# A change to a kernel

A Trainium2 kernel in Tile. Each change is traced through the code before it is run; then its result is given, and at the end why.

## The inputs

From the reference program:

~~~python
D_MODEL = 2048
BATCH = 1
SEQ = 512
DEPTH = 2
N_HEADS_MLA = 8
QK_NOPE_DIM = 128
QK_ROPE_DIM = 64
V_HEAD_DIM = 128
Q_LORA_RANK = 512
KV_LORA_RANK = 256
D_MLA = N_HEADS_MLA * V_HEAD_DIM
ROPE_THETA = 10000.0
Q_BLOCK = 128
POOL_WINDOWS = (2, 4, 8, 16)
N_POOL_GROUPS = 4
POOL_GROUP_DIM = 128
D_POOL = N_POOL_GROUPS * POOL_GROUP_DIM
N_CONV_HEADS = 4
CONV_HEAD_DIM = 128
D_CONV = N_CONV_HEADS * CONV_HEAD_DIM
CONV_WIDTH = 3
D_MIX = D_MLA + D_POOL + D_CONV
SPLIT_SIZES = (Q_LORA_RANK, KV_LORA_RANK, QK_ROPE_DIM, D_MLA, D_POOL, D_POOL, D_CONV, D_CONV, D_CONV, D_CONV)
D_IN_PROJ = sum(SPLIT_SIZES)
LN_EPS = 1e-5
RMS_EPS = 1e-6
DEEPNORM_ALPHA = (2 * DEPTH) ** 0.25
DEEPNORM_BETA = (8 * DEPTH) ** -0.25
DEPTH_2 = 1
D_MIX_2 = D_MODEL
WIDTH_A = D_MIX_2 // 2
WIDTH_B = D_MIX_2 - WIDTH_A
CHUNK = 128
HEADS_A = 8
DH_A = WIDTH_A // HEADS_A
HEADS_B = 16
DH_B = WIDTH_B // HEADS_B
EPS = 1e-6
D_IN = sum(SPLIT_SIZES_2)
_drawn_inputs = setup_inputs
def setup_inputs(seed=0):
    out = dict(first_inputs(seed))
    for name, value in second_inputs(seed + 1).items():
        if name != "x":
            out[name + "_2"] = value
    return out
def setup_inputs(seed=0):
    import zlib
    import numpy as np
    out = dict(_drawn_inputs(seed))
    spreads = {}
    factors = {'emb_ln_g': 4.664,
     'emb_ln_b': 4.542,
     'q_norm_g': 8.0,
     'kv_norm_g': 8.0,
     'pool_scale': 3.975,
     'b_out': 39.936,
     'ln_g': 3.599,
     'ln_b': 3.256,
     'b_ada_2': 15.752,
     'ln_v_b_2': 64.0,
     'norm_g_2': 2.765,
     'ln_v_g_2': 6.971,
     'b_s_2': 6.475}
    for name, (base, spread) in spreads.items():
        noise = np.random.default_rng([zlib.crc32(name.encode()), seed]).standard_normal(out[name].shape)
        drawn = base * np.exp(spread * noise) if base else spread * noise
        out[name] = __import__('jax').numpy.asarray(drawn.astype(out[name].dtype))
    for name, factor in factors.items():
        out[name] = (out[name] * factor).astype(out[name].dtype)
    return out
~~~

## The kernel

This version passes the check below. Parts that the changes do not touch are left out, as marked.

~~~python
import math
from contextlib import ExitStack
import concourse.bass as bass
import concourse.tile as tile
from concourse import mybir
from concourse.masks import make_identity
from concourse._compat import with_exitstack
F32 = mybir.dt.float32
F32R = mybir.dt.float32r
I32 = mybir.dt.int32
AF = mybir.ActivationFunctionType
ALU = mybir.AluOpType
ADD, SUB, MUL, MAX, MIN = ALU.add, ALU.subtract, ALU.mult, ALU.max, ALU.min
P = 128
S_LEN = 512
D = 2048
KD = D // P
TB = S_LEN // P
DEPTH = 2
ALPHA = (2 * DEPTH) ** 0.25
MLA_SCALE = (128 + 64) ** -0.5
NEG = -1.0e30
LN_EPS = 1e-5
RMS_EPS = 1e-6
OUT_JOINT = 2
PACE_MLA = (3.0, 2.0, 2.0)
PACE_FOX = (2.5, 1.5, 1.5)
PACE_LN = ((14.0, 4.0), (7.0, 1.5))
PACE_LN2 = ((24.0, 4.0), (14.0, 1.0))
PACE_ADA = 14.0
WINDOWS = (2, 4, 8, 16)
PTJ = 384
PTN = 4 * PTJ + P
def f32(ap):
    return ap.bitcast(F32)
@with_exitstack
def tile_model(ctx: ExitStack, tc: tile.TileContext, a: dict, out: bass.AP, stop=None):
    nc = tc.nc
    ctx.enter_context(tc.manual_schedule(engines={mybir.EngineType.PE}))
    V, S, G, T, Y = nc.vector, nc.scalar, nc.gpsimd, nc.tensor, nc.sync
    pool = ctx.enter_context(tc.tile_pool(name="sb", bufs=1))
    psum = ctx.enter_context(tc.tile_pool(name="ps", bufs=2, space=bass.MemoryType.PSUM))
    dram = ctx.enter_context(tc.tile_pool(name="dr", bufs=1, space=bass.MemoryType.DRAM))
    def sb(shape, tag, dtype=F32, bufs=1):
        return pool.tile(shape, dtype, tag=tag, name=tag, bufs=bufs)
    def ps(tag, shape=(P, 512)):
        return psum.tile(list(shape), F32, tag=tag, name=tag, bufs=2)
# ... lines 48 to 58 left out
    HI = sb([P, KD, S_LEN], "HI", F32R)
    LO = sb([P, KD, S_LEN], "LO", F32R)
    MZ = sb([P, KD, S_LEN], "MZ")
    res_d = dram.tile([S_LEN, D], F32, name="res_d")
    mod_d = dram.tile([3, D], F32, name="mod_d")
    fr_d = dram.tile([16, S_LEN], F32, name="fr_d")
    def z_block(tb):
        return MZ[:, 4 * tb:4 * tb + 4, :].rearrange("p k n -> p (k n)")
    def rows_of(tb):
        return slice(tb * P, (tb + 1) * P)
    def cols_of(nf):
        return slice(nf * 512, (nf + 1) * 512)
    def bcast(row_ap, tag, width=D, into=None):
        t = sb([P, width], tag) if into is None else into
        Y.dma_start(t, row_ap.partition_broadcast(P))
        return t
    def split(hi, lo, src):
        S.copy(hi, src)
        V.tensor_tensor(lo, src, f32(hi), op=SUB)
    def tmp(shape=(P, 512), dtype=F32):
        return sb(list(shape), "tmp", dtype, bufs=2)
    clock = [0.0]
    live = []
    class Side:
        def __init__(self, gen, delay):
            self.gen, self.due, self.done = gen, clock[0] + delay, False
        def step(self):
            d = next(self.gen, None)
            if d is None:
                self.done = True
                live.remove(self)
            else:
                self.due = clock[0] + d
    def spawn(gen, delay=0.0):
        side = Side(gen, delay)
        live.append(side)
        return side
    def tick(units=1.0):
        clock[0] += units
        for side in list(live):
            while not side.done and side.due <= clock[0]:
                side.step()
    def finish(side):
        while not side.done:
            side.step()
    raw_tags = ["wr"]
    raw_next = [0]
    def raw_tile():
        raw_next[0] += 1
        return sb([P, 1024], raw_tags[raw_next[0] % len(raw_tags)], bufs=2)
    def wslots():
        return sb([P, 512], "wh", F32R, bufs=4), sb([P, 512], "wl", F32R, bufs=4)
    def wsplit(raw, k, c):
        n = min(k, 512 // c)
        parts = []
        for k0 in range(0, k, n):
            hi, lo = wslots()
            split(hi[:, 0:n * c], lo[:, 0:n * c], raw[:, k0 * c:(k0 + n) * c])
            parts += [(hi[:, j * c:(j + 1) * c], lo[:, j * c:(j + 1) * c]) for j in range(n)]
        return parts
    def load_half(w, half, c0, width=P):
        raw = raw_tile()
        Y.dma_start(raw[:, 0:8 * width].rearrange("p (k c) -> p k c", c=width),
                    w[half * 1024:(half + 1) * 1024, c0:c0 + width].rearrange("(k p) c -> p k c", p=P))
        return raw
    def load_cols(w, c0, rev=False):
        parts = {}
        for half in ((1, 0) if rev else (0, 1)):
            p = wsplit(load_half(w, half, c0), 8, P)
            for j in range(8):
                parts[8 * half + j] = p[j]
        return parts
    def load_dest(w, c0, half, dest):
        raw = load_half(w, half, c0)
        hi, lo = dest[0][half], dest[1][half]
        for q in range(2):
            c = slice(q * 512, (q + 1) * 512)
            split(hi[:, c], lo[:, c], raw[:, c])
        return {8 * half + j: (hi[:, j * P:(j + 1) * P], lo[:, j * P:(j + 1) * P]) for j in range(8)}
    def load_stacked(w, c0, width, gap, tags):
        parts = {}
        n = gap + width
        for half in range(2):
            raw = load_half(w, half, c0, width)[:, 0:8 * width].rearrange("p (k c) -> p k c", c=width)
            t = sb([P, 1024], tags[half], F32R)
            if gap > width:
                zero = tmp([P, 512])
                V.memset(zero[:, 0:8 * n], 0.0)
                V.tensor_copy(t[:, 0:8 * n], zero[:, 0:8 * n])
            t = t[:, 0:8 * n].rearrange("p (k c) -> p k c", c=n)
            split(t[:, :, 0:width], t[:, :, gap:n], raw)
            for j in range(8):
                parts[8 * half + j] = t[:, j, :]
        return parts
    def load_rows(w, r0, c0, c=512):
        raw = raw_tile()
        Y.dma_start(raw[:, 0:2 * c].rearrange("p (k c) -> p k c", k=2),
                    w[r0:r0 + 256, c0:c0 + c].rearrange("(k p) c -> p k c", p=P))
        return wsplit(raw, 2, c)
    def mm3(dst, lh, ll, rh, rl, start, stop_):
        T.matmul(dst, lhsT=lh, rhs=rh, start=start, stop=False)
        T.matmul(dst, lhsT=lh, rhs=rl, start=False, stop=False)
        T.matmul(dst, lhsT=ll, rhs=rh, start=False, stop=stop_)
    def proj_span(acc, parts, t0, t1, rev=False, need=None):
        ks = list(range(8, 16)) + list(range(8)) if rev else list(range(KD))
        for k in ks:
            if need is not None:
                need(k)
            mm3(acc[:, t0:t1], *parts[k], HI[:, k, t0:t1], LO[:, k, t0:t1], k == ks[0], k == ks[-1])
            tick((t1 - t0) / 512)
    def stacked_span(acc, parts, t0, t1, need=None):
        for k in range(KD):
            if need is not None:
                need(k)
            m = parts[k].shape[1]
            T.matmul(acc[0:m, t0:t1], lhsT=parts[k], rhs=HI[:, k, t0:t1], start=k == 0, stop=False)
            T.matmul(acc[0:m, t0:t1], lhsT=parts[k], rhs=LO[:, k, t0:t1], start=False, stop=k == KD - 1)
            tick((t1 - t0) / 768)
    def proj(w, c0, rev=False):
        acc = ps("acc")
        proj_span(acc, load_cols(w, c0, rev), 0, S_LEN, rev)
        return acc
    def gate2(dst, acc):
        t = tmp()
        S.activation(t, acc, AF.Tanh, scale=0.5)
        V.scalar_tensor_tensor(out=dst, in0=t, scalar=1.0, in1=acc, op0=ADD, op1=MUL)
    def rsqrt(dst, src, mul, eps):
        n = dst.shape[1]
        t = sb([P, 4], "rsq", bufs=2)
        V.tensor_scalar(t[:, 0:n], in0=src, scalar1=mul, scalar2=eps, op0=MUL, op1=ADD)
        G.tensor_tensor(dst, t[:, 0:n], mhalf[:, 0:n], op=ALU.pow)
    def new_stats():
        return sb([P, 4, 6], "stats", bufs=4)
    def to_features(tbs, norm, gcol, bcol, keep, lead, pace, count):
        tok = slice(tbs[0] * P, tbs[0] * P + 256)
        for tb in tbs:
            norm(tb)
        yield lead
        for b in range(8):
            c = 2 * b
            tp = ps("pt", (P, 2, 256))
            for ci in range(2):
                for t, tb in enumerate(tbs):
                    T.transpose(tp[:, ci, t * P:(t + 1) * P], z_block(tb)[:, (c + ci) * P:(c + ci + 1) * P], ident)
            x = tmp([P, 2, 256])
            for ci in range(2):
                g, o = gcol(c + ci), bcol(c + ci)
                if b % 2:
                    S.activation(x[:, ci, :], tp[:, ci, :], AF.Identity, scale=g, bias=o)
                else:
                    V.tensor_scalar(x[:, ci, :], in0=tp[:, ci, :], scalar1=g, scalar2=o, op0=MUL, op1=ADD)
            split(HI[:, c:c + 2, tok], LO[:, c:c + 2, tok], x)
            count[0] += 1
            yield pace
        if keep:
            for tb in tbs:
                yield 8.0
                Y.dma_start(res_d[rows_of(tb), :], z_block(tb))
    def normalise(tb, stats):
        z = z_block(tb)
        mv = sb([P, 2], "mv", bufs=4)
        V.bn_aggr(mv, stats)
        rstd = sb([P, 1], "rstd", bufs=4)
        rsqrt(rstd, mv[:, 1:2], 1.0, LN_EPS)
        for nf in range(4):
            p = z[:, cols_of(nf)]
            V.tensor_scalar(p, in0=p, scalar1=mv[:, 0:1], scalar2=rstd, op0=SUB, op1=MUL)
# ... lines 226 to 240 left out
        V.reduce_sum(s1, ss, axis=mybir.AxisListType.X)
# ... lines 242 to 249 left out
    for tb in range(2):
        for h in range(2):
            c = slice(h * 1024, (h + 1) * 1024)
            Y.dma_start(z_block(tb)[:, c], a["x"][0, rows_of(tb), c])
    Y.dma_start(cst, a["consts"])
    def vectors(srcs, tag):
        vrow = tmp()
        n = 0
        for src in srcs:
            Y.dma_start(vrow[n:n + src.shape[0], 0:P], src)
            n += src.shape[0]
        vps = ps("at")
        T.transpose(vps[:, 0:n], vrow[0:n, 0:P], ident[0:n, 0:n])
        v = sb([P, n], tag)
        V.tensor_copy(v, vps[:, 0:n])
        return v
    def col(v, n):
        return lambda k: v[:, n + k:n + k + 1]
    def rows128(x):
        return x.rearrange("l (k p) -> (l k) p", p=P)
# ... lines 270 to 274 left out
    V.tensor_scalar(vec[:, 12:20], in0=vec[:, 12:20], scalar1=0.5, scalar2=None, op0=MUL)
    cond = sb([P, 16], "cond")
    S.activation(cond, vec[:, 44:60], AF.Tanh, scale=0.5)
    V.scalar_tensor_tensor(out=cond, in0=cond, scalar=1.0, in1=vec[:, 44:60], op0=ADD, op1=MUL)
    V.tensor_scalar(cond, in0=cond, scalar1=0.5, scalar2=None, op0=MUL)
    for tb in range(2, TB):
        Y.dma_start(z_block(tb), a["x"][0, rows_of(tb), :])
    def emb_norm(tb):
        st = new_stats()
        for nf in range(4):
            V.bn_stats(st[:, nf, :], z_block(tb)[:, cols_of(nf)])
        normalise(tb, st)
    half_count = [[0], [0]]
    halves = [spawn(to_features((0, 1), emb_norm, col(emb_v, 0), col(emb_v, 16), True, 100.0, 0.5, half_count[0])),
              spawn(to_features((2, 3), emb_norm, col(emb_v, 0), col(emb_v, 16), True, 5.0, 1.5, half_count[1]), 4.0)]
    halves[0].step()
    def qg(l, k):
        return vec[:, l * 4 + k:l * 4 + k + 1]
    def kvg(l, k):
        return vec[:, 8 + l * 2 + k:9 + l * 2 + k]
    def psc(l, k):
        return vec[:, 12 + l * 4 + k:13 + l * 4 + k]
    def cw(l, w, k):
        return vec[:, 20 + l * 12 + w * 4 + k:21 + l * 12 + w * 4 + k]
    rc = sb([P, 512], "rc")
    rsn = sb([P, 512], "rs")
    def rotary_tables():
        w = sb([P, 3, 528], "pt")
# ... lines 303 to 306 left out
        V.tensor_scalar(ang, in0=ang, scalar1=cst[:, 0:1], scalar2=None, op0=MUL)
# ... lines 308 to 310 left out
        c2 = math.floor((two_pi - c1) * 2.0 ** 20) / 2.0 ** 20
        c3 = two_pi - c1 - c2
        lim = 3.1415925
        for dst, quarter in ((rsn, 0.0), (rc, 0.25)):
            V.tensor_scalar(k_, in0=ang, scalar1=1.0 / two_pi, scalar2=quarter, op0=MUL, op1=ADD)
            V.tensor_scalar(k_, in0=k_, scalar1=magic, scalar2=None, op0=ADD)
            V.tensor_scalar(k_, in0=k_, scalar1=magic, scalar2=None, op0=SUB)
            V.scalar_tensor_tensor(out=r_, in0=k_, scalar=-c1, in1=ang, op0=MUL, op1=ADD)
            V.scalar_tensor_tensor(out=r_, in0=k_, scalar=-c2, in1=r_, op0=MUL, op1=ADD)
            V.scalar_tensor_tensor(out=r_, in0=k_, scalar=-c3, in1=r_, op0=MUL, op1=ADD)
            if quarter:
                V.tensor_scalar(r_, in0=r_, scalar1=math.pi / 2, scalar2=None, op0=ADD)
            V.tensor_scalar(r_, in0=r_, scalar1=lim, scalar2=-lim, op0=MIN, op1=MAX)
            S.activation(dst, r_, AF.Sin)
        V.tensor_scalar(rsn, in0=rsn, scalar1=cst[:, 1:2], scalar2=None, op0=MUL)
    def ada_steps(pace):
        w = a["w_ada_2"][0]
        for j in range(12):
            acc = sb([P, 512], "ada")
            for kk in range(8):
                t = raw_tile().rearrange("p (k c) -> p k c", k=2)
                Y.dma_start(t, w[kk * 256:(kk + 1) * 256, j * 512:(j + 1) * 512].rearrange("(k p) c -> p k c", p=P))
                for k2 in range(2):
                    k = 2 * kk + k2
                    if k == 0:
                        V.tensor_scalar(acc, in0=t[:, 0, :], scalar1=cond[:, 0:1], scalar2=None, op0=MUL)
                    else:
                        V.scalar_tensor_tensor(out=acc, in0=t[:, k2, :], scalar=cond[:, k:k + 1], in1=acc,
                                               op0=MUL, op1=ADD)
                yield pace
            row = ps("at")
            T.matmul(row[0:1, :], lhsT=ones[:, 0:1], rhs=acc, start=True, stop=True)
            rb = tmp()
            Y.dma_start(rb[0:1, :], a["b_ada_2"][:, j * 512:(j + 1) * 512])
            V.tensor_tensor(rb[0:1, :], row[0:1, :], rb[0:1, :], op=ADD)
            if 4 <= j < 8:
                ng = tmp()
                Y.dma_start(ng[0:1, :], a["norm_g_2"][:, (j - 4) * 512:(j - 3) * 512])
                V.scalar_tensor_tensor(out=rb[0:1, :], in0=rb[0:1, :], scalar=1.0, in1=ng[0:1, :],
                                       op0=ADD, op1=MUL)
            Y.dma_start(mod_d[j // 4:j // 4 + 1, (j % 4) * 512:(j % 4 + 1) * 512], rb[0:1, :])
        yield 0.0
    def softmax_block(s, n, mx, scale):
        nb = sb([P, 1], "nb", bufs=2)
        V.tensor_scalar(nb, in0=mx, scalar1=-1.0, scalar2=1.0 if scale is None else scale, op0=MUL, op1=MUL)
        sm = sb([P, 1], "sm", bufs=2)
        S.activation(s[:, 0:n], s[:, 0:n], AF.Exp, bias=nb, scale=1.0 if scale is None else scale, accum_out=sm)
        V.reciprocal(sm, sm)
        G.tensor_scalar(s[:, 0:n], in0=s[:, 0:n], scalar1=sm, scalar2=1.0, op0=MUL, op1=MUL)
    def transpose_probs(pth, s, i):
        tp = ps("pt", (P, 4, P))
        for j in range(i + 1):
            T.transpose(tp[:, j, :], s[:, j * P:(j + 1) * P], ident)
        n = (i + 1) * PTJ
        o = i * P
        hi = pth[:, o:o + n].rearrange("p (j c) -> p j c", c=PTJ)[:, :, 0:P]
        o += PTN - 2 * P
        lo = pth[:, o:o + n].rearrange("p (j c) -> p j c", c=PTJ)[:, :, 2 * P:3 * P]
        split(hi, lo, tp[:, 0:i + 1, :])
    def probs_t(pth, j):
        o = j * (PTJ + P)
        n = (TB - j) * P
        return pth[:, o:o + n], pth[:, PTN + o:PTN + o + n]
    def heads_pair(scores, values, d1, d2, dpv):
        prev = None
        pths = {}
        for b in range(9):
            if b < 8:
                h, i = divmod(b, 4)
                if i == 0:
                    pths[h] = sb([P, 2 * PTN], "pt", F32R)
                s = scores(h, i)
                yield d1
            else:
                yield d1
            if prev is not None:
                ph, pi, ps_ = prev
                transpose_probs(pths[ph], ps_, pi)
                yield d2
                if pi == 3:
                    yield dpv
                    values(ph, pths[ph])
            if b < 8:
                prev = (h, i, s)
    def rope(acc):
        x = tmp()
        t = tmp()
        S.copy(x, acc)
        for q in range(4):
            s_, d_ = slice(32 * (q ^ 1), 32 * (q ^ 1) + 32), slice(32 * q, 32 * q + 32)
            V.tensor_tensor(t[d_, :], x[s_, :], rsn[s_, :], op=MUL)
        V.tensor_tensor(x, x, rc, op=MUL)
        V.tensor_tensor(x, x, t, op=ADD)
        return x
    def token_sums(sq, dst):
        for tb in range(TB):
            T.matmul(dst[:, tb:tb + 1], lhsT=sq[:, rows_of(tb)], rhs=ones[:, 0:1], start=True, stop=True)
    def q_tail(sqa, rq):
        yield 4.0
        rp = ps("at")
        token_sums(sqa, rp)
        rsqrt(rq, rp[:, 0:4], 1.0 / 512, RMS_EPS)
        V.tensor_scalar(rq, in0=rq, scalar1=MLA_SCALE, scalar2=None, op0=MUL)
    def kv_tail(sqa, raw, kv):
        yield 4.0
        rp = ps("at")
        token_sums(sqa, rp)
        rk = sb([P, 4], "rk")
        rsqrt(rk, rp[:, 0:4], 1.0 / 256, RMS_EPS)
        dg = tmp([P, 4, P])
        for tb in range(TB):
            V.tensor_scalar(dg[:, tb, :], in0=ident, scalar1=rk[:, tb:tb + 1], scalar2=None, op0=MUL)
        yield 6.0
        rb = ps("at")
        for tb in range(TB):
            T.matmul(rb[:, rows_of(tb)], lhsT=ones, rhs=dg[:, tb, :], start=True, stop=True)
        for c in range(2):
            V.tensor_tensor(raw[:, c, :], raw[:, c, :], rb, op=MUL)
        split(kv[:, 0], kv[:, 1], raw)
    def first_tiles(loads, spans):
        accs = [ps(t) for t in ("acc", "acc", "at")]
        for (t0, t1), half in (((0, 256), 0), ((256, 512), 1)):
            def need(k, half=half):
                while half_count[half][0] < min(8, k // 2 + 3):
                    halves[half].step()
            for acc, parts, span in zip(accs, loads, spans):
                span(acc, parts, t0, t1, need=need)
        while half_count[1][0] < 8:
            halves[1].step()
        return accs
    def extra_dests():
        d1 = ([sb([P, 1024], "m1", F32R, bufs=2) for _ in range(2)], [sb([P, 1024], "m2", F32R, bufs=2) for _ in range(2)])
        t = sb([P, 2048], "l3", F32R)
        d2 = ([t[:, 0:1024], t[:, 1024:2048]], [sb([P, 1024], "kr", F32R), sb([P, 1024], "q1", F32R)])
        return d1, d2
    def mla_latents(l, loads):
        w = a["w_in"][l]
        first = first_tiles(loads, (proj_span,) * 3)
        qh = sb([P, 4, 512], "l0", F32R)
        ql = sb([P, 4, 512], "l1", F32R)
        kv = sb([P, 2, 2, 512], "l2", F32R)
        sqa = sb([P, 512], "s", bufs=2)
        for c in range(4):
            acc = first[c] if c < 3 else proj(w, c * P)
            sq = sqa if c == 0 else tmp()
            S.activation(sq, acc, AF.Square)
            S.activation(qh[:, c, :], acc, AF.Identity, scale=qg(l, c))
            V.scalar_tensor_tensor(out=ql[:, c, :], in0=acc, scalar=qg(l, c), in1=f32(qh)[:, c, :], op0=MUL, op1=SUB)
            if c:
                G.tensor_tensor(sqa, sqa, sq, op=ADD)
        rq = sb([P, 4], "rq")
        spawn(q_tail(sqa, rq))
        if l == 0:
            rotary_tables()
        raw = sb([P, 2, 512], "m1", bufs=2)
        sqa = sb([P, 512], "s", bufs=2)
        for c in range(2):
            acc = proj(w, 512 + c * P)
            sq = sqa if c == 0 else tmp()
            S.activation(sq, acc, AF.Square)
            S.activation(raw[:, c, :], acc, AF.Identity, scale=kvg(l, c))
        G.tensor_tensor(sqa, sqa, sq, op=ADD)
        spawn(kv_tail(sqa, raw, kv))
        acc = ps("acc")
        stacked_span(acc, load_stacked(w, 768, 64, 64, ("kr", "q1")), 0, S_LEN)
        r = rope(acc)
        t = tmp()
        S.copy(t[0:64, :], r[64:128, :])
        S.copy(t[64:128, :], r[0:64, :])
        V.tensor_tensor(r, r, t, op=ADD)
        kr = sb([P, 2, 512], "kr", F32R)
        split(kr[:, 0, :], kr[:, 1, :], r)
        return qh, ql, kv, kr, rq
    def mla_pair(l, p, lat, before):
        qh, ql, kv, kr, rq = lat
        w_uq, w_ukv = a["w_uq"][l], a["w_ukv"][l]
        uq = []
        for half in range(2):
            raw = raw_tile()
            dst = raw[:, 0:768].rearrange("p (k c) -> p k c", k=2)
            src = w_uq[half * 256:(half + 1) * 256, p * 384:(p + 1) * 384].rearrange("(k p) (h c) -> p k h c", p=P, h=2)
            for k in range(2):
                Y.dma_start(dst[:, k, 0:256].rearrange("p (h c) -> p h c", h=2), src[:, k, :, 0:128])
                Y.dma_start(dst[:, k, 256:384].rearrange("p (h c) -> p h c", h=2), src[:, k, :, 128:192])
            uq += wsplit(raw, 2, 384)
        def up_q(c):
            acc = ps("acc")
            for k in range(4):
                hi, lo = uq[k]
                mm3(acc, hi[:, c:c + P], lo[:, c:c + P], qh[:, k, :], ql[:, k, :], k == 0, k == 3)
                tick()
            return acc
        r = rope(up_q(256))
        q1 = sb([P, 2, 512], "q1", F32R)
        S.copy(q1[0:64, 0, :], r[0:64, :])
        V.tensor_tensor(q1[64:128, 0, :], r[0:64, :], f32(q1)[0:64, 0, :], op=SUB)
        S.copy(q1[64:128, 1, :], r[64:128, :])
        V.tensor_tensor(q1[0:64, 1, :], r[64:128, :], f32(q1)[64:128, 1, :], op=SUB)
        qn, kn = [], []
        for h in range(2):
            acc = up_q(h * P)
            t = sb([P, 2, 512], "m1", F32R, bufs=2)
            split(t[:, 0, :], t[:, 1, :], acc)
            qn.append(t)
        ukv = load_rows(w_ukv, 0, p * 512)
        for h in range(2):
            acc = ps("acc")
            for k in range(2):
                hi, lo = ukv[k]
                c = h * 256
                mm3(acc, hi[:, c:c + P], lo[:, c:c + P], kv[:, 0, k, :], kv[:, 1, k, :], k == 0, k == 1)
                tick()
            t = sb([P, 2, 512], "m2", F32R, bufs=2)
            split(t[:, 0, :], t[:, 1, :], acc)
            kn.append(t)
        if before is not None:
            finish(before)
        v = sb([P, 2, 4, 256], "l3", F32R)
        for half in range(2):
            acc = ps("acc", (P, 2, 256))
            for t2 in range(2):
                tb = 2 * half + t2
                tt = rows_of(tb)
                for k in range(2):
                    wv_h, wv_l = (x.rearrange("p (h c) -> p h c", h=2)[:, :, P:2 * P] for x in ukv[k])
                    mm3(acc[:, t2, :], kv[:, 0, k, tt], kv[:, 1, k, tt], wv_h, wv_l, k == 0, k == 1)
            split(v[:, 0, 2 * half:2 * half + 2, :], v[:, 1, 2 * half:2 * half + 2, :], acc)
        def scores(h, i):
            n = (i + 1) * P
            ii = slice(i * P, n)
            sc = ps("sc")
            lhs = ((qn[h][:, 0, ii], kn[h][:, 0, 0:n]), (qn[h][:, 0, ii], kn[h][:, 1, 0:n]),
                   (qn[h][:, 1, ii], kn[h][:, 0, 0:n]),
                   (q1[:, h, ii], kr[:, 0, 0:n]), (q1[:, h, ii], kr[:, 1, 0:n]))
            for m, (x, y) in enumerate(lhs):
# ... lines 546 to 552 left out
        def values(h, pth):
            head = 2 * p + h
            acc = ps("sc")
            for j in range(TB):
                vh = v[:, 0, j, h * P:(h + 1) * P]
                vl = v[:, 1, j, h * P:(h + 1) * P]
                mm3(acc[:, j * P:512], vh, vl, *probs_t(pth, j), j == 0, j == TB - 1)
            V.scalar_tensor_tensor(out=MZ[:, head, :], in0=acc, scalar=0.5, in1=MZ[:, head, :], op0=MUL, op1=MUL)
        return heads_pair(scores, values, *PACE_MLA)
    def pool_group(l, g):
        w = a["w_in"][l]
        win = WINDOWS[g]
        gate2(MZ[:, 8 + g, :], proj(w, 2368 + g * P))
        acc = proj(w, 1856 + g * P)
        b = sb([P, 3, 528], "pt")
        V.memset(b[:, :, 0:16], 0.0)
        S.copy(b[:, 0, 16:528], acc)
        cur, sh = 0, 1
        while sh < win:
            nx = 1 if cur != 1 else 2
            G.tensor_tensor(b[:, nx, 16:528], b[:, cur, 16:528], b[:, cur, 16 - sh:528 - sh], op=ADD)
            cur, sh = nx, 2 * sh
        sums = b[:, cur, 16:528]
        c0 = 2 + (win - 2) - int(math.log2(win)) + 1
        V.tensor_tensor(sums[:, 0:win - 1], sums[:, 0:win - 1], cst[:, c0:c0 + win - 1], op=MUL)
        V.scalar_tensor_tensor(out=sums, in0=sums, scalar=1.0 / win, in1=b[:, 0, 16:528], op0=MUL, op1=SUB)
        xs = sb([P, 2, 512], "m2", F32R, bufs=2)
        split(xs[:, 0, :], xs[:, 1, :], sums)
        raw = tmp([P, P])
        Y.dma_start(raw, a["w_pool"][l, g])
        wp = sb([P, 2, P], "q1", F32R)
        split(wp[:, 0, :], wp[:, 1, :], raw)
        def product():
            yield 16.0
            acc = ps("at")
            mm3(acc, wp[:, 0, :], wp[:, 1, :], xs[:, 0, :], xs[:, 1, :], True, True)
            m = MZ[:, 8 + g, :]
            V.scalar_tensor_tensor(out=m, in0=acc, scalar=psc(l, g), in1=m, op0=MUL, op1=MUL)
        spawn(product())
    def conv_group(l, g):
        w = a["w_in"][l]
        m = MZ[:, 12 + g, :]
        gate2(m, proj(w, 4416 + g * P))
        acc = proj(w, 3392 + g * P)
        V.scalar_tensor_tensor(out=m, in0=acc, scalar=0.5, in1=m, op0=MUL, op1=MUL)
        b = sb([P, 3, 528], "pt")
        V.memset(b[:, 1, 14:16], 0.0)
        acc = proj(w, 2880 + g * P)
        S.copy(b[:, 0, 0:512], acc)
        acc = proj(w, 3904 + g * P)
        V.tensor_tensor(b[:, 1, 16:528], acc, b[:, 0, 0:512], op=MUL)
        y = b[:, 2, 0:512]
        V.tensor_scalar(y, in0=b[:, 1, 14:526], scalar1=cw(l, 0, g), scalar2=None, op0=MUL)
        V.scalar_tensor_tensor(out=y, in0=b[:, 1, 15:527], scalar=cw(l, 1, g), in1=y, op0=MUL, op1=ADD)
        V.scalar_tensor_tensor(out=y, in0=b[:, 1, 16:528], scalar=cw(l, 2, g), in1=y, op0=MUL, op1=ADD)
        V.tensor_tensor(m, m, y, op=MUL)
    def out_proj(w, order, ready, prep, evac, done, hook):
        def to_operand(k):
            ready(k)
            split(HI[:, k, :], LO[:, k, :], MZ[:, k, :])
        for k in order[0:2]:
            to_operand(k)
        first = True
        groups = [((0, 1, 2, 3), nf) for nf in range(OUT_JOINT)]
        groups += [((0, 1), nf) for nf in range(OUT_JOINT, 4)] + [((2, 3), nf) for nf in range(OUT_JOINT, 4)]
        for gi, (tbs, nf) in enumerate(groups):
            if len(tbs) == 4:
                tags = ("acc", "acc", "at", "at") if gi % 2 == 0 else ("sc", "sc", "pt", "pt")
            else:
                tags = ("sc",) * 2 if gi == len(groups) - 1 else (("acc", "at")[gi % 2],) * 2
            accs = [ps(t) for t in tags]
            if not first:
                held = [prep(tb, nf) for tb in tbs] if len(tbs) == 2 else None
            if gi == 1:
                raw_tags[:] = ["wr", "m1"]
            if gi == len(groups) - 1:
                raw_tags[:] = ["wr"]
                hook()
            for kk in range(8):
                ks = order[2 * kk:2 * kk + 2]
                wp = load_rows(w, ks[0] * P, nf * 512)
                if first and kk < 7:
                    for k in order[2 * kk + 2:2 * kk + 4]:
                        to_operand(k)
                for k2, k in enumerate(ks):
                    for tb, acc in zip(tbs, accs):
                        tt = rows_of(tb)
                        mm3(acc, HI[:, k, tt], LO[:, k, tt], *wp[k2], kk == 0 and k2 == 0, kk == 7 and k2 == 1)
                        tick()
            if first or len(tbs) == 4:
                held = [None] * len(tbs)
            for tb, acc, r in zip(tbs, accs, held):
                evac(tb, nf, acc, prep(tb, nf) if r is None else r)
            if nf == 3:
                done(tbs)
            first = False
    for i, d in enumerate(extra_dests()):
        loads.append({})
        for half in range(2):
            loads[-1].update(load_dest(a["w_in"][0], (i + 1) * P, half, d))
    for l in range(DEPTH):
        w = a["w_in"][l]
        lat = mla_latents(l, loads)
        if l == 0:
            ada = spawn(ada_steps(PACE_ADA))
        for g in range(4):
            pool_group(l, g)
        for g in range(4):
            conv_group(l, g)
        side = None
        for p in range(4):
            att = mla_pair(l, p, lat, side)
            side = spawn(att, 4.0)
            for h in range(2):
                head = 2 * p + h
                gate2(MZ[:, head, :], proj(w, 832 + head * P, rev=head == 7))
        if l == DEPTH - 1:
            finish(ada)
        pg = a["emb_ln_g"] if l == 0 else a["ln_g"][l - 1]
        pb = a["emb_ln_b"] if l == 0 else a["ln_b"][l - 1]
        g_r = bcast(pg, "l0")
        b_r = bcast(pb, "l1")
        bo = bcast(a["b_out"][l], "l2")
        V.tensor_scalar(g_r, in0=g_r, scalar1=ALPHA, scalar2=None, op0=MUL)
        V.scalar_tensor_tensor(out=b_r, in0=b_r, scalar=ALPHA, in1=bo, op0=MUL, op1=ADD)
        if l == DEPTH - 1:
            g_b = bcast(a["ln_g"][l], "l2")
            b_b = []
            mod_v = vectors((mod_d[1:2, :].rearrange("o (k p) -> (o k) p", p=P),
                             mod_d[0:1, :].rearrange("o (k p) -> (o k) p", p=P)), "vec2")
        stats = {tb: new_stats() for tb in range(TB)}
        nxt = {}
        def ready(k):
            if k >= 6 and k < 8:
                finish(side)
        def prep(tb, nf):
            r = sb([P, 512], "s", bufs=2)
            c = cols_of(nf)
            Y.dma_start(r, res_d[rows_of(tb), c])
            G.tensor_tensor(r, r, g_r[:, c], op=MUL)
            G.tensor_tensor(r, r, b_r[:, c], op=ADD)
            return r
        def evac(tb, nf, acc, r):
            zp = MZ[:, 4 * tb + nf, :]
            V.tensor_tensor(zp, acc, r, op=ADD)
            V.bn_stats(stats[tb][:, nf, :], zp)
        def done(tbs):
            half = tbs[0] // 2
            for h in ((0, 1) if len(tbs) == 4 else (half,)):
                def norm(tb):
                    if l + 1 < DEPTH:
                        normalise(tb, stats[tb])
                    else:
                        if not b_b:
                            b_b.append(bcast(a["ln_b"][l], "l3"))
                        affine_rms(tb, stats[tb], g_b, b_b[0])
                if l + 1 < DEPTH:
                    gc, bc = col(emb_v, 32), col(emb_v, 48)
                else:
                    gc, bc = col(mod_v, 0), col(mod_v, 16)
                half_count[h] = [0]
                halves[h] = spawn(to_features((2 * h, 2 * h + 1), norm, gc, bc, l + 1 < DEPTH,
                                              *(PACE_LN if l + 1 < DEPTH else PACE_LN2)[h], half_count[h]))
                halves[h].step()
        def hook():
            if l + 1 < DEPTH:
                d1, d2 = extra_dests()
                nxt["loads"] = [{}, {}]
                def load():
                    w = a["w_in"][l + 1]
                    for i, d in enumerate((d1, d2)):
                        for half in range(2):
                            nxt["loads"][i].update(load_dest(w, (i + 1) * P, half, d))
                            yield 7.0
                spawn(load())
            else:
                d1 = ([sb([P, 1024], "m1", F32R, bufs=2) for _ in range(2)],
                      [sb([P, 1024], "m2", F32R, bufs=2) for _ in range(2)])
                w2 = a["w_in_2"][0]
                nxt["loads"] = [{}, {}]
                def load():
                    for half in range(2):
                        nxt["loads"][0].update(load_dest(w2, 2048, half, d1))
                        yield 7.0
                    nxt["loads"][1].update(load_stacked(w2, 7168, 16, 32, ("kr", "q1")))
                spawn(load())
        out_proj(a["w_out"][l], list(range(8, 16)) + list(range(8)), ready, prep, evac, done, hook)
        loads = [load_cols(a["w_in"][l + 1] if l + 1 < DEPTH else a["w_in_2"][0], 0)] + nxt["loads"]
    w = a["w_in_2"][0]
    first = first_tiles(loads, (proj_span, proj_span, stacked_span))
    def u_evac(h, acc):
        S.activation(MZ[:, h, :], acc, AF.Gelu)
    def g_evac(h, acc):
        t = tmp()
        gate2(t, acc)
        V.scalar_tensor_tensor(out=MZ[:, h, :], in0=t, scalar=0.5, in1=MZ[:, h, :], op0=MUL, op1=MUL)
    u_evac(0, first[0])
    g_evac(0, first[1])
    bf = sb([P, 1], "ss", bufs=2)
    Y.dma_start(bf[0:16, :], a["b_f_2"].rearrange("l h -> h l"))
    fz = sb([P, 512], "s", bufs=2)
    fa = sb([P, 512], "s", bufs=2)
    r16 = slice(0, 16)
    acc = first[2]
    S.copy(fa[r16, :], acc[32:48, :])
    V.scalar_tensor_tensor(out=fz[r16, :], in0=acc[r16, :], scalar=bf[r16, :], in1=fa[r16, :], op0=ADD, op1=ADD)
    V.scalar_tensor_tensor(out=fa[r16, :], in0=fz[r16, :], scalar=-1.0, in1=fz[r16, :], op0=MUL, op1=MIN)
    S.activation(fa[r16, :], fa[r16, :], AF.Exp)
    S.activation(fa[r16, :], fa[r16, :], AF.Ln, bias=1.0)
    V.scalar_tensor_tensor(out=fa[r16, :], in0=fz[r16, :], scalar=0.0, in1=fa[r16, :], op0=MIN, op1=SUB)
# ... lines 763 to 767 left out
    wt_h = sb([P, 8, P], "m1", F32R, bufs=2)
    wt_l = sb([P, 8, P], "m1", F32R, bufs=2)
# ... lines 770 to 775 left out
    def prepare():
        yield 12.0
        fps = ps("at")
        for tb in range(TB):
            T.transpose(fps[:, tb * 16:(tb + 1) * 16], fz[r16, rows_of(tb)], ident[r16, r16])
        V.tensor_copy(ft, fps[:, 0:64])
        for half in range(2):
            tp = ps("pt", (P, 4, P))
            for c in range(4):
                T.transpose(tp[:, c, :], ws[:, 4 * half + c, :], ident)
            split(wt_h[:, 4 * half:4 * half + 4, :], wt_l[:, 4 * half:4 * half + 4, :], tp)
            yield 2.0
    spawn(prepare())
    def tokens_proj(c0, nf, evac):
        accs = [ps(t) for t in (("at", "at", "sc", "sc") if nf == 0 else ("pt", "pt", "acc", "acc"))]
        for kk in range(8):
            wp = load_rows(w, kk * 256, c0 + nf * 512)
            for k2 in range(2):
                k = 2 * kk + k2
                for tb in range(TB):
                    tt = rows_of(tb)
                    mm3(accs[tb], HI[:, k, tt], LO[:, k, tt], *wp[k2], k == 0, k == KD - 1)
                    tick()
        for tb in (2, 3, 0, 1):
            evac(tb, nf, accs[tb])
    def u_gate(h):
        u_evac(h, proj(w, h * P))
        g_evac(h, proj(w, 2048 + h * P))
# ... lines 804 to 809 left out
    def va_evac(tb, nf, acc):
        S.activation(va[tb // 2][:, tb % 2, nf * 512:(nf + 1) * 512], acc, AF.Gelu)
    for nf in range(2):
        tokens_proj(1024, nf, va_evac)
    def va_norm(tb):
        x = va[tb // 2][:, tb % 2, :]
        st = sb([P, 4, 6], "stats", bufs=4)
        for nf in range(2):
            V.bn_stats(st[:, nf, :], x[:, nf * 512:(nf + 1) * 512])
        mv = sb([P, 2], "mv", bufs=4)
        V.bn_aggr(mv, st[:, 0:2, :])
        rstd = sb([P, 1], "rstd", bufs=4)
        rsqrt(rstd, mv[:, 1:2], 1.0, RMS_EPS)
        V.scalar_tensor_tensor(out=x, in0=x, scalar=mv[:, 0:1], in1=lvg[:, 0, :], op0=SUB, op1=MUL)
        V.scalar_tensor_tensor(out=x, in0=x, scalar=rstd, in1=lvg[:, 1, :], op0=MUL, op1=ADD)
    def va_norms():
        for tb in range(TB):
            va_norm(tb)
            yield 16.0
# ... lines 829 to 834 left out
            vv = sb([P, 2, 1024], "l3", F32R)
# ... lines 836 to 848 left out
    def b_gate(c):
        gate2(MZ[:, 8 + c, :], proj(w, 6144 + c * P))
# ... lines 851 to 855 left out
    def vb_evac(tb, nf, acc):
        src = acc.rearrange("p (h c) -> p h c", c=64)
        hs = slice(8 * nf, 8 * nf + 8)
        split(vb[tb][:, hs, 0:64], vb[tb][:, hs, 64:128], src)
    for nf in range(2):
        tokens_proj(5120, nf, vb_evac)
    HALF = (slice(0, 64), slice(64, 128))
    def fox_project(p):
        acc = proj(w, 3072 + p * P)
        q = sb([P, 2, 512], "m1", F32R, bufs=2)
# ... lines 866 to 870 left out
        acc = proj(w, 4096 + p * P)
# ... lines 872 to 898 left out
        def values(h, pth):
            head = 2 * p + h
            acc = ps("sc")
            for j in range(TB):
                ph, pl = probs_t(pth, j)
# ... lines 904 to 913 left out
    for p in range(8):
        finish(side)
        side = spawn(att, 4.0)
        if p < 7:
            att = fox_project(p + 1)
# ... lines 919 to 923 left out
    def prep2(tb, nf):
        r = sb([P, 512], "s", bufs=2)
        Y.dma_start(r, res_d[rows_of(tb), cols_of(nf)])
        return r
    def evac2(tb, nf, acc, r):
        c = cols_of(nf)
        zp = MZ[:, 4 * tb + nf, :]
        V.tensor_tensor(zp, acc, gate_b[:, c], op=MUL)
        V.tensor_tensor(zp, zp, r, op=ADD)
        t = tmp()
        S.activation(t, zp, AF.Square, accum_out=ssq[tb][:, nf:nf + 1])
        V.tensor_tensor(zp, zp, fin_g[:, c], op=MUL)
    def store(tbs):
        for tb in tbs:
# ... lines 938 to 941 left out
            for nf in range(4):
                zp = MZ[:, 4 * tb + nf, :]
                if (tb + nf) % 2:
                    S.activation(zp, zp, AF.Copy, scale=r)
                else:
                    V.tensor_scalar(zp, in0=zp, scalar1=r, scalar2=None, op0=MUL)
                if nf % 2:
                    Y.dma_start(out[0, rows_of(tb), (nf - 1) * 512:(nf + 1) * 512], z_block(tb)[:, (nf - 1) * 512:(nf + 1) * 512])
    def ready2(k):
        if k == 15:
            finish(side)
    out_proj(a["w_out_2"][0], list(range(16)), ready2, prep2, evac2, store, lambda: None)
_INS = ["x", "positions", "emb_ln_g", "emb_ln_b", "w_in", "q_norm_g", "kv_norm_g", "w_uq", "w_ukv", "w_pool",
        "pool_scale", "conv_w", "w_out", "b_out", "ln_g", "ln_b", "c_2", "norm_g_2", "w_ada_2", "b_ada_2", "w_in_2",
        "ln_v_g_2", "ln_v_b_2", "w_s_2", "b_s_2", "b_f_2", "w_out_2", "final_g_2"]
def _consts():
    import numpy as np
    c = np.zeros((128, 32), np.float32)
    freq = np.float32(10000.0) ** (-np.arange(32, dtype=np.float32) / np.float32(32))
    c[:, 0] = np.tile(freq, 4)
    c[:, 1] = np.tile(np.repeat(np.array([1.0, -1.0], np.float32), 32), 2)
    col = 2
    for w in (2, 4, 8, 16):
        for t in range(w - 1):
            c[:, col] = np.float32(w / (t + 1))
            col += 1
    return c
def kernel(**inputs):
    import numpy as np
    import concourse.bacc as bacc
    from concourse.bass_utils import run_bass_kernel_spmd
    nc = bacc.Bacc("TRN2", target_bir_lowering=False, num_devices=1)
    arrays, args = {}, {}
    data = {name: inputs[name] for name in _INS}
    data["consts"] = _consts()
    for name, value in data.items():
        v = np.ascontiguousarray(value)
        arrays[f"in_{name}_dram"] = v
        args[name] = nc.dram_tensor(f"in_{name}_dram", v.shape, mybir.dt.from_np(v.dtype), kind="ExternalInput").ap()
    out = nc.dram_tensor("out_0_dram", (1, S_LEN, D), F32, kind="ExternalOutput").ap()
    with tile.TileContext(nc) as tc:
        tile_model(tc, args, out)
    r = run_bass_kernel_spmd(nc, [arrays], core_ids=[0])
    return r.results[0]["out_0_dram"]
~~~

## The check

Each version is built for the chip and then run in the instruction-level simulator with its race detector on. The run must end, and the outputs must be finite and agree with the reference within bounds. A version can fail by a data race, a semaphore race, a deadlock, NaN or inf, wrong values, a read of memory that it has not written, or a refusal by the build. The simulator fills memory that was never written with NaN and refuses most reads of bytes that still belong to an earlier tile. Tile gives a tile its slot at its first write; tiles of one tag take their slots in the order in which the code first writes them, while other ready work may be reordered; a deadlock over slots is found when the kernel is built.

## Change 1, to the kernel above

~~~diff
--- before.py
+++ after.py
@@ -23,11 +23,14 @@
 LN_EPS = 1e-5
 RMS_EPS = 1e-6
 OUT_JOINT = 2
+AHEAD = 45
+AHEAD_DMA = 0
 PACE_MLA = (3.0, 2.0, 2.0)
 PACE_FOX = (2.5, 1.5, 1.5)
 PACE_LN = ((14.0, 4.0), (7.0, 1.5))
 PACE_LN2 = ((24.0, 4.0), (14.0, 1.0))
-PACE_ADA = 14.0
+PACE_ADA = 8.0
+ADA_CUT = (44, 52, 96)
 WINDOWS = (2, 4, 8, 16)
 PTJ = 384
 PTN = 4 * PTJ + P
@@ -113,13 +116,15 @@
         parts = []
         for k0 in range(0, k, n):
             hi, lo = wslots()
-            split(hi[:, 0:n * c], lo[:, 0:n * c], raw[:, k0 * c:(k0 + n) * c])
+            with tc.high_priority(offset=AHEAD):
+                split(hi[:, 0:n * c], lo[:, 0:n * c], raw[:, k0 * c:(k0 + n) * c])
             parts += [(hi[:, j * c:(j + 1) * c], lo[:, j * c:(j + 1) * c]) for j in range(n)]
         return parts
     def load_half(w, half, c0, width=P):
-        raw = raw_tile()
-        Y.dma_start(raw[:, 0:8 * width].rearrange("p (k c) -> p k c", c=width),
-                    w[half * 1024:(half + 1) * 1024, c0:c0 + width].rearrange("(k p) c -> p k c", p=P))
+        with tc.high_priority(offset=AHEAD_DMA):
+            raw = raw_tile()
+            Y.dma_start(raw[:, 0:8 * width].rearrange("p (k c) -> p k c", c=width),
+                        w[half * 1024:(half + 1) * 1024, c0:c0 + width].rearrange("(k p) c -> p k c", p=P))
         return raw
     def load_cols(w, c0, rev=False):
         parts = {}
@@ -151,9 +156,10 @@
                 parts[8 * half + j] = t[:, j, :]
         return parts
     def load_rows(w, r0, c0, c=512):
-        raw = raw_tile()
-        Y.dma_start(raw[:, 0:2 * c].rearrange("p (k c) -> p k c", k=2),
-                    w[r0:r0 + 256, c0:c0 + c].rearrange("(k p) c -> p k c", p=P))
+        with tc.high_priority(offset=AHEAD_DMA):
+            raw = raw_tile()
+            Y.dma_start(raw[:, 0:2 * c].rearrange("p (k c) -> p k c", k=2),
+                        w[r0:r0 + 256, c0:c0 + c].rearrange("(k p) c -> p k c", p=P))
         return wsplit(raw, 2, c)
     def mm3(dst, lh, ll, rh, rl, start, stop_):
         T.matmul(dst, lhsT=lh, rhs=rh, start=start, stop=False)
@@ -323,21 +329,33 @@
             V.tensor_scalar(r_, in0=r_, scalar1=lim, scalar2=-lim, op0=MIN, op1=MAX)
             S.activation(dst, r_, AF.Sin)
         V.tensor_scalar(rsn, in0=rsn, scalar1=cst[:, 1:2], scalar2=None, op0=MUL)
-    def ada_steps(pace):
+    ada_acc = [None]
+    def ada_steps(first, last, pace):
         w = a["w_ada_2"][0]
-        for j in range(12):
-            acc = sb([P, 512], "ada")
-            for kk in range(8):
-                t = raw_tile().rearrange("p (k c) -> p k c", k=2)
-                Y.dma_start(t, w[kk * 256:(kk + 1) * 256, j * 512:(j + 1) * 512].rearrange("(k p) c -> p k c", p=P))
-                for k2 in range(2):
-                    k = 2 * kk + k2
-                    if k == 0:
-                        V.tensor_scalar(acc, in0=t[:, 0, :], scalar1=cond[:, 0:1], scalar2=None, op0=MUL)
-                    else:
-                        V.scalar_tensor_tensor(out=acc, in0=t[:, k2, :], scalar=cond[:, k:k + 1], in1=acc,
-                                               op0=MUL, op1=ADD)
-                yield pace
+        buf = sb([P, 2, 2, 512], "l3")
+        def load(s):
+            j, kk = divmod(s, 8)
+            Y.dma_start(buf[:, s % 2], w[kk * 256:(kk + 1) * 256, j * 512:(j + 1) * 512].rearrange("(k p) c -> p k c", p=P))
+        for s in range(first, min(first + 2, last)):
+            load(s)
+        yield pace
+        for s in range(first, last):
+            j, kk = divmod(s, 8)
+            if kk == 0:
+                ada_acc[0] = sb([P, 512], "ada")
+            acc = ada_acc[0]
+            for k2 in range(2):
+                k = 2 * kk + k2
+                t = buf[:, s % 2, k2, :]
+                if k == 0:
+                    V.tensor_scalar(acc, in0=t, scalar1=cond[:, 0:1], scalar2=None, op0=MUL)
+                else:
+                    V.scalar_tensor_tensor(out=acc, in0=t, scalar=cond[:, k:k + 1], in1=acc, op0=MUL, op1=ADD)
+            if s + 2 < last:
+                load(s + 2)
+            yield pace
+            if kk < 7:
+                continue
             row = ps("at")
             T.matmul(row[0:1, :], lhsT=ones[:, 0:1], rhs=acc, start=True, stop=True)
             rb = tmp()
@@ -349,7 +367,6 @@
                 V.scalar_tensor_tensor(out=rb[0:1, :], in0=rb[0:1, :], scalar=1.0, in1=ng[0:1, :],
                                        op0=ADD, op1=MUL)
             Y.dma_start(mod_d[j // 4:j // 4 + 1, (j % 4) * 512:(j % 4 + 1) * 512], rb[0:1, :])
-        yield 0.0
     def softmax_block(s, n, mx, scale):
         nb = sb([P, 1], "nb", bufs=2)
         V.tensor_scalar(nb, in0=mx, scalar1=-1.0, scalar2=1.0 if scale is None else scale, op0=MUL, op1=MUL)
@@ -397,9 +414,9 @@
         t = tmp()
         S.copy(x, acc)
         for q in range(4):
-            s_, d_ = slice(32 * (q ^ 1), 32 * (q ^ 1) + 32), slice(32 * q, 32 * q + 32)
-            V.tensor_tensor(t[d_, :], x[s_, :], rsn[s_, :], op=MUL)
+            S.dma_start(t[32 * q:32 * q + 32, :], x[32 * (q ^ 1):32 * (q ^ 1) + 32, :])
         V.tensor_tensor(x, x, rc, op=MUL)
+        V.tensor_tensor(t, t, rsn, op=MUL)
         V.tensor_tensor(x, x, t, op=ADD)
         return x
     def token_sums(sq, dst):
@@ -493,8 +510,12 @@
                 Y.dma_start(dst[:, k, 0:256].rearrange("p (h c) -> p h c", h=2), src[:, k, :, 0:128])
                 Y.dma_start(dst[:, k, 256:384].rearrange("p (h c) -> p h c", h=2), src[:, k, :, 128:192])
             uq += wsplit(raw, 2, 384)
+        turn = [0]
+        def bank(shape=(P, 512)):
+            turn[0] += 1
+            return ps(("at", "acc")[turn[0] % 2], shape)
         def up_q(c):
-            acc = ps("acc")
+            acc = bank()
             for k in range(4):
                 hi, lo = uq[k]
                 mm3(acc, hi[:, c:c + P], lo[:, c:c + P], qh[:, k, :], ql[:, k, :], k == 0, k == 3)
@@ -514,7 +535,7 @@
             qn.append(t)
         ukv = load_rows(w_ukv, 0, p * 512)
         for h in range(2):
-            acc = ps("acc")
+            acc = bank()
             for k in range(2):
                 hi, lo = ukv[k]
                 c = h * 256
@@ -527,7 +548,7 @@
             finish(before)
         v = sb([P, 2, 4, 256], "l3", F32R)
         for half in range(2):
-            acc = ps("acc", (P, 2, 256))
+            acc = bank((P, 2, 256))
             for t2 in range(2):
                 tb = 2 * half + t2
                 tt = rows_of(tb)
@@ -653,12 +674,12 @@
     for l in range(DEPTH):
         w = a["w_in"][l]
         lat = mla_latents(l, loads)
-        if l == 0:
-            ada = spawn(ada_steps(PACE_ADA))
+        ada = spawn(ada_steps(0, ADA_CUT[0], PACE_ADA) if l == 0 else ada_steps(ADA_CUT[1], ADA_CUT[2], PACE_ADA))
         for g in range(4):
             pool_group(l, g)
         for g in range(4):
             conv_group(l, g)
+        finish(ada)
         side = None
         for p in range(4):
             att = mla_pair(l, p, lat, side)
@@ -666,8 +687,6 @@
             for h in range(2):
                 head = 2 * p + h
                 gate2(MZ[:, head, :], proj(w, 832 + head * P, rev=head == 7))
-        if l == DEPTH - 1:
-            finish(ada)
         pg = a["emb_ln_g"] if l == 0 else a["ln_g"][l - 1]
         pb = a["emb_ln_b"] if l == 0 else a["ln_b"][l - 1]
         g_r = bcast(pg, "l0")
@@ -736,6 +755,8 @@
                         yield 7.0
                     nxt["loads"][1].update(load_stacked(w2, 7168, 16, 32, ("kr", "q1")))
                 spawn(load())
+        if l == 0:
+            spawn(ada_steps(ADA_CUT[0], ADA_CUT[1], PACE_ADA))
         out_proj(a["w_out"][l], list(range(8, 16)) + list(range(8)), ready, prep, evac, done, hook)
         loads = [load_cols(a["w_in"][l + 1] if l + 1 < DEPTH else a["w_in_2"][0], 0)] + nxt["loads"]
     w = a["w_in_2"][0]
@@ -959,7 +980,7 @@
     c = np.zeros((128, 32), np.float32)
     freq = np.float32(10000.0) ** (-np.arange(32, dtype=np.float32) / np.float32(32))
     c[:, 0] = np.tile(freq, 4)
-    c[:, 1] = np.tile(np.repeat(np.array([1.0, -1.0], np.float32), 32), 2)
+    c[:, 1] = np.tile(np.repeat(np.array([-1.0, 1.0], np.float32), 32), 2)
     col = 2
     for w in (2, 4, 8, 16):
         for t in range(w - 1):
~~~

### Trace

1. The diff, hunk by hunk.
- Constants: `AHEAD`, `AHEAD_DMA`, `PACE_ADA` 14 to 8, `ADA_CUT = (44, 52, 96)`.
- `wsplit`, `load_half`, `load_rows`: splits and loads placed under `tc.high_priority`; tags wh, wl, wr unchanged.
- `ada_steps`: takes a range of 96 steps, reads weights into `buf`, tag l3, two halves; the accumulator is kept in `ada_acc`; its row still uses PSUM tag "at".
- `rope`: four DMAs from the ScalarE queue swap the 32-row blocks of `x` into `t`, then a multiply by `rsn`.
- `mla_pair`: `bank` alternates tags "acc" and "at".
- Main loop: ada runs 0..44 in layer 0, 52..96 in layer 1, finished before the pairs; 44..52 is spawned just before layer 0's `out_proj`.
- `_consts`: column 1 has its signs swapped.

2. Rope values. Formerly `t[d_, :] = x[s_, :] * rsn[s_, :]`, with column 1 positive on the first 32 rows and negative on the next. For d = 0..31 the source was 32..63, so the sign was -1. Now `t` receives x of rows 32..63 and is multiplied by rsn of rows 0..31, which column 1 = -1 makes negative. Rows 32..63 get +1 both times. Column 0 repeats every 32 rows, so the angle is the same. The values agree. The four DMAs fill all 128 rows of `t` before the multiply reads them, and Tile tracks that dependency. Both multiply operands now start at partition 0, which also suits the Trainium skill's advice on two SBUF inputs.

3. High priority. Does it change which bytes are written? The `raw` tile is still written before `split` reads it, and the dependencies are data ones. It moves priority only; AHEAD_DMA is 0.

4. Ada arithmetic. `buf[:, s % 2]` is [P, 2, 512], matching the DMA's "p k c". Range 0..44: loads 0 and 1, then step s loads s+2 after reading half s % 2; the half is the same, and the overwrite is ordered after the read. The last step, 43, loads nothing since 45 < 44 is false. Step 44 has j = 5, kk = 4, continuing the accumulator begun at s = 40. Step 48 makes a new one, and step 52 (j = 6, kk = 4) continues it. Step 95 ends j = 11, with its row emitted on the following step, reached by `finish(ada)`. All twelve rows reach `mod_d` before `vectors` reads it.

5. Tag l3 (one slot, 8192 bytes per partition both for `buf` and for the other users). Layer 0: the first user is `extra_dests`, read in `first_tiles` before ada starts. Then `buf`, which `finish(ada)` ends before `v`. At layer 0's `out_proj`, is `v` of pair 3 still needed when the new `buf` is requested? That side is spawned 32 ticks before `out_proj` (two `proj` of 16). With paces (3, 2, 2) and delay 4 its events fall at 4, 7, 10, 12, 15, ..., with `values` for head 1 at 51, so 19 ticks inside `out_proj`. The new loads are emitted at tick 1 and need that slot; they merely wait. The PE instructions of `values` come at tick 19 and do not depend on `buf`, provided no PE instruction that needs `buf` is emitted before tick 19. That leaves the tick of the row matmul to be found.

6. The row matmul's tick. With C the clock at `out_proj`, `spawn` gives due = C. Tick C+1: loads 44 and 45, yield 8. C+9: s = 44. C+17: s = 45. C+25: s = 46. C+33: s = 47, kk = 7, vector work, yield 8. C+41: `row = ps("at")` and `T.matmul(row[0:1, :], ...)`. This is after 19, so l3 itself closes.

7. Which PSUM slots are held at C+41? Group gi = 0 of `out_proj` has `tags = ("acc", "acc", "at", "at")`, and `ps` gives `bufs=2`. During kk = 0, k2 = 0, the matmuls for tb = 0..3 write all four, so both "at" slots are taken by the fourth tick. The group ticks 8 x 2 x 4 = 64 times. At C+41 it is in kk = 5 (ticks 41 to 48), with the accumulations for tb = 2 and 3 unfinished. `evac`, the only reader of these accumulators, is called after the kk loop. So `row` is a third "at" tile, first written while both slots are live.

8. Can the write wait harmlessly? The kernel opens `tc.manual_schedule(engines={mybir.EngineType.PE})`, which takes PE out of the free reordering and keeps the code's order. In that order the `row` matmul stands before the remaining matmuls of group 0. It needs an "at" slot; the slot is released after `evac` of an "at" accumulator; `evac` needs the matmuls up to kk = 7; those sit behind `row` on PE. A cycle.

9. Does the earlier pace escape the same thing? Spawned after `mla_latents`, ada ran 576 ticks before `out_proj`: pool 128, conv 256, pairs 4 x 48 = 192. Rows came at 1 + 112n: 561, then 673, 785. Group 0 spans 576 to 640 and saw none; 673 fell in group 1 ("sc", "pt"); 785 fell in gi = 4 ("acc"). So that placement never met two held "at" slots. The new one does, by the counted ticks.

10. Other uses of "at". In `mla_pair`, `bank` tiles are each evacuated by a following split or copy, and ada is finished by then. In layer 0's pool phase, rows start at tick 73, while projections use "acc" and `product` releases its slot at once. Layer 1's ada likewise ends within 384 ticks, since 1 + 8 x 45 = 361. No other holder of both slots overlaps a row.

11. Hidden parts: `scores`, `affine_rms` and the later layers are partly left out; none of them releases group 0's accumulators early, because `evac` is printed.

12. Weighing: the rope and the split ranges hold; the l3 handover holds. The cycle of steps 7 and 8 follows from the emitted order on every schedule that keeps PE in code order. The forecast is a deadlock over the "at" slots, found when the kernel is built. The remaining doubt is whether the manual schedule is strictly code order.

Verdict before the run: it deadlocks (chance of passing: 14 in 100).

### Result

The version deadlocked.

~~~text
DeadlockException: Deadlock detected!
Tile m1_5467 (needed by I-5468, InstDMACopy from kernel.py::161) is waiting for a slot of tag 'm1' (without tag= or offset=, a tile's tag is its name) of pool 'sb' (bufs=2); all of that tag's slots are held by m1_5329, m1_5399.
Tile s_5313 (needed by I-5314, InstDMACopy from kernel.py::710) is waiting for a slot of tag 's' (without tag= or offset=, a tile's tag is its name) of pool 'sb' (bufs=2); all of that tag's slots are held by s_5301, s_5307.
Tile pt_7598 (needed by I-7599, InstMemset from kernel.py::589) is waiting for a slot of tag 'pt' (without tag= or offset=, a tile's tag is its name) of pool 'sb' (bufs=1); all of that tag's slots are held by pt_7416.
Tile wh_5267 (needed by I-5269, InstTensorCopy from kernel.py::79) is waiting for a slot of tag 'wh' (without tag= or offset=, a tile's tag is its name) of pool 'sb' (bufs=4); all of that tag's slots are held by wh_5175, wh_5179, wh_5226, wh_5230.
Tile at_5190 (needed by I-5191, InstMatmult from kernel.py::360) is waiting for a slot of tag 'at' (without tag= or offset=, a tile's tag is its name) of pool 'ps' (bufs=2); all of that tag's slots are held by at_4904, at_4905.
Tile ada_5199 (needed by I-5200, InstTensorScalarPtr from kernel.py::351) is waiting for a slot of tag 'ada' (without tag= or offset=, a tile's tag is its name) of pool 'sb' (bufs=1); all of that tag's slots are held by ada_2757.
Tile wr_5433 (needed by I-5434, InstDMACopy from kernel.py::161) is waiting for a slot of tag 'wr' (without tag= or offset=, a tile's tag is its name) of pool 'sb' (bufs=2); all of that tag's slots are held by wr_5265, wr_5365.
If the tiles on a line above must be live at the same time, raise bufs= for their tag or give some of them another tag.
  line 1003, in kernel: with tile.TileContext(nc) as tc:
~~~

## Trying a fix

Steps 7 and 8 found it: `at_5190` is the `row` matmul's output (line 360), and `at_4904` and `at_4905` are group 0's accumulators. `ada_5199` waits for `ada_2757`, which that matmul reads. The repair must move the row past `evac`; a spawn delay does so.

~~~diff
--- before.py
+++ after.py
@@ -757,5 +757,5 @@
                 spawn(load())
         if l == 0:
-            spawn(ada_steps(ADA_CUT[0], ADA_CUT[1], PACE_ADA))
+            spawn(ada_steps(ADA_CUT[0], ADA_CUT[1], PACE_ADA), 40.0)
         out_proj(a["w_out"][l], list(range(8, 16)) + list(range(8)), ready, prep, evac, done, hook)
         loads = [load_cols(a["w_in"][l + 1] if l + 1 < DEPTH else a["w_in_2"][0], 0)] + nxt["loads"]
~~~

The loads start at C+40, after `values` at C+19, and the row comes at C+80. Group 1 spans C+64 to C+128 on "sc" and "pt", so both "at" slots can free without later PE work. The side ends at C+112, before "at" returns at C+160 and `hook` takes l3 at C+224. What remains is a hidden fault in the `bank` rotation, the priorities or the left-out lines; a pass is likely. Chance of passing: 84 in 100.

The patched version passed the check.

The run confirms that a later spawn removes the deadlock; it was not run on a chip. The repair did not have to move the row past `evac`, as was said before the run: another PSUM tag with a free slot at C+41 would also break the cycle, though that was not run. The patch cures the fault: the row lands in group 1, and pace, cuts and buffer stay as the change set them. It gives up the weight loads and ada steps under the first 40 ticks of `out_proj`. The priorities and the `bank` rotation passed with the whole, not alone. No printed place shows the same slip.

## Why change 1 failed

The rule that decides is the emitted PE order under `manual_schedule`, together with slot release by `evac`; both come from the code, and the message fits them. What protected these lines before was the timing of the rows: they fell at 561, 673 and 785 on a clock where group 0 spans 576 to 640, so none met group 0 while it held both "at" slots.

On a chip. The build stops while the instructions are being ordered, so no program exists and nothing reaches a chip.

The trace in hindsight. Steps 6 to 8 decided it. The recount agrees: kk = 5 covers ticks 41 to 48, the 576 ticks are 128 + 256 + 192, and 785 falls in gi = 4, tagged "acc". The result settles the doubt left in step 12, since an `InstMatmult` waiting for "at" is what code order on PE predicts. Step 5's handover of l3 is supported: no "l3" tile is among the waiting ones. The patched version passes with the same `buf`, but its loads come at C+40, so it does not test a load at tick 1. Step 11 left unseen lines aside and gave a printed reason why they could not free the accumulators early.

To carry over. When a side generator with matmuls on a PSUM tag is spawned at a new place or pace under manual PE order, count the tick of each first write to that tag and check that no group then open holds all its slots until later matmuls.
